# A change to a kernel

A Trainium2 kernel in raw Bass. Each change is traced through the code before it is run; then its result is given, and at the end why.

## The inputs

From the reference program:

~~~python
D_MODEL = 1024
BATCH = 1
SEQ = 1024
DEPTH = 2
N_MIXERS = 3
EPS = 1e-6
NEG_BIG = -1e30
POOL_WINDOWS = (2, 4, 8, 16)
POOL_WIDTH = 2 * D_MODEL
POOL_GROUP = POOL_WIDTH // len(POOL_WINDOWS)
ATT_GROUPS = ((128, 1), (512, 4), (2048, 16))
ATT_HEAD_DIM = 128
ATT_HEADS = D_MODEL // ATT_HEAD_DIM
ATT_WIDTH = ATT_HEADS * ATT_HEAD_DIM
ROPE_DIM = ATT_HEAD_DIM // 4
ROPE_THETA = 500000.0
RET_HEADS = 4
RET_QK_DIM = D_MODEL // RET_HEADS
RET_V_DIM = 2 * D_MODEL // RET_HEADS
RET_QK = RET_HEADS * RET_QK_DIM
RET_V = RET_HEADS * RET_V_DIM
RET_CHUNK = 128
RET_THETA = 10000.0
RET_DECAY_BASE = 5.0
N_POOL_LAYERS = len(range(0, DEPTH, N_MIXERS))
N_ATT_LAYERS = len(range(1, DEPTH, N_MIXERS))
N_RET_LAYERS = len(range(2, DEPTH, N_MIXERS))
kernel_name = "hybrid_pool_dilattn_retention_encoder"
F32 = jnp.float32
_drawn_inputs = setup_inputs
def setup_inputs(seed: int = 0) -> dict:
    key = jax.random.key(seed)
    ks = jax.random.split(key, 20)
    n_g = len(ATT_GROUPS)
    def dense(k, shape, fan_in):
        return jax.random.normal(k, shape, F32) * (fan_in ** -0.5)
    def gain(k, shape):
        return 1.0 + 0.02 * jax.random.normal(k, shape, F32)
    x = jax.random.normal(ks[0], (BATCH, SEQ, D_MODEL), F32)
    pool_norm = gain(ks[1], (N_POOL_LAYERS, D_MODEL))
    pool_w_in = dense(ks[2], (N_POOL_LAYERS, D_MODEL, 2 * POOL_WIDTH), D_MODEL)
    pool_w_group = dense(ks[3], (N_POOL_LAYERS, len(POOL_WINDOWS), POOL_GROUP, POOL_GROUP), POOL_GROUP)
    pool_scale = gain(ks[4], (N_POOL_LAYERS, POOL_WIDTH))
    pool_w_out = dense(ks[5], (N_POOL_LAYERS, POOL_WIDTH, D_MODEL), POOL_WIDTH)
    att_norm = gain(ks[6], (N_ATT_LAYERS, D_MODEL))
    att_w_in = dense(ks[7], (N_ATT_LAYERS, D_MODEL, 3 * n_g * ATT_WIDTH + ATT_WIDTH), D_MODEL)
    att_q_norm = gain(ks[8], (N_ATT_LAYERS, n_g, ATT_HEAD_DIM))
    att_k_norm = gain(ks[9], (N_ATT_LAYERS, n_g, ATT_HEAD_DIM))
    att_w_out = dense(ks[10], (N_ATT_LAYERS, ATT_WIDTH, D_MODEL), ATT_WIDTH)
    ret_norm = gain(ks[11], (N_RET_LAYERS, D_MODEL))
    ret_w_in = dense(ks[12], (N_RET_LAYERS, D_MODEL, 4 * RET_QK + 2 * RET_V), D_MODEL)
    ret_decay = (RET_DECAY_BASE + jnp.arange(RET_HEADS, dtype=F32))[None, None, :] \
        + 0.1 * jax.random.normal(ks[13], (N_RET_LAYERS, 2, RET_HEADS), F32)
    ret_w_out = dense(ks[14], (N_RET_LAYERS, RET_V, D_MODEL), RET_V)
    return {"x": x,
            "pool_norm": pool_norm, "pool_w_in": pool_w_in, "pool_w_group": pool_w_group,
            "pool_scale": pool_scale, "pool_w_out": pool_w_out,
            "att_norm": att_norm, "att_w_in": att_w_in, "att_q_norm": att_q_norm,
            "att_k_norm": att_k_norm, "att_w_out": att_w_out,
            "ret_norm": ret_norm, "ret_w_in": ret_w_in, "ret_decay": ret_decay, "ret_w_out": ret_w_out}
def setup_inputs(seed=0):
    import zlib
    import numpy as np
    out = dict(_drawn_inputs(seed))
    spreads = {}
    factors = {'pool_norm': 3.948,
     'pool_scale': 6.204,
     'att_norm': 8.0,
     'att_q_norm': 8.0,
     'att_k_norm': 8.0}
    for name, (base, spread) in spreads.items():
        noise = np.random.default_rng([zlib.crc32(name.encode()), seed]).standard_normal(out[name].shape)
        drawn = base * np.exp(spread * noise) if base else spread * noise
        out[name] = __import__('jax').numpy.asarray(drawn.astype(out[name].dtype))
    for name, factor in factors.items():
        out[name] = (out[name] * factor).astype(out[name].dtype)
    return out
~~~

## The kernel

This version passes the check below. Parts that the changes do not touch are left out, as marked.

~~~python
from contextlib import ExitStack
import concourse.bass as bass
from concourse import mybir
F32 = mybir.dt.float32
F32R = mybir.dt.float32r
I32 = mybir.dt.int32
ALU = mybir.AluOpType
ACT = mybir.ActivationFunctionType
AX_X = mybir.AxisListType.X
P = 128
EPS = 1e-6
ROPE = 32
SIDE = 64
STRIDE = (1, 4, 8)
WINDOWS = (2, 4, 8, 16)
PAD = 8
def encoder_program(nc, x, pool_norm, pool_w_in, pool_w_group, pool_scale, pool_w_out, att_norm, att_w_in,
                    att_q_norm, att_k_norm, att_w_out, ident_d, mask0_d, mask1_d, mask2_d, cos_d, sin_d,
                    edge_d, out):
    T, D = x.shape[1], x.shape[2]
    TB, KD = T // P, D // P
    PW = pool_w_out.shape[1]
    NG = len(WINDOWS)
    GB = PW // NG // P
    HD = P
    H = D // HD
    NA = len(STRIDE)
    HALF = 4
    SCALE = float(HD) ** -0.5
    TPAD = T + SIDE
    KW = T + 2 * SIDE
    NCHUNK = (H // HALF) * NA
    Q, K, V = range(3)
    PARTS = (K, V, Q)
# ... lines 35 to 38 left out
    x1_d = nc.dram_tensor("x1_spill", (T, D), F32, kind="Internal").ap()
    u_d = nc.dram_tensor("u_spill", (NA, H, P, T), F32, kind="Internal").ap()
    st_d = nc.dram_tensor("stat_spill", (NA, 2, H, T), F32, kind="Internal").ap()
    o_d = nc.dram_tensor("merged_spill", (H, P, T), F32, kind="Internal").ap()
    f_d = nc.dram_tensor("factor_spill", (NA, H, T), F32, kind="Internal").ap()
    def cols(w, j, n, k0, k):
        return w[k0 * P:(k0 + k) * P, j:j + n].rearrange("(k p) c -> p k c", p=P)
    units = []
    unit_of = {}
    def add(key, src, k, n):
        unit_of[key] = len(units)
        units.append((src, k, n))
    for g in range(NG):
        def wout_units(gg, pair):
            for i in range(2):
                add(("O", gg, pair, i), cols(w_out0, 0, D, gg * GB + 2 * pair + i, 1), 1, D)
        def wgroup_unit(pair):
            add(("M", g, pair), cols(pool_w_group[0, g], 256 * pair, 256, 0, GB), GB, 256)
        def win_unit(kind, c):
            add((kind, g, c), cols(w_in0, (g * GB + c) * P + (PW if kind == "G" else 0), P, 0, KD), KD, P)
# ... lines 59 to 72 left out
    for half in range(H // HALF):
# ... lines 74 to 80 left out
    for hf in range(2):
        for i in range(4):
            add(("Z", hf, i), cols(w_out1, hf * 512, 512, 2 * i, 2), 2, 512)
    NU = len(units)
    R0, R1, RAW = 4, 6, 2
    def slot(u):
        return u % R0 if u < UNITS0 else (u - UNITS0) % R1
    ctx = ExitStack()
    with ctx:
        def sb(name, shape, dt, stack=ctx):
            return stack.enter_context(nc.sbuf_tensor(name, shape, dt))
        sems = {}
        def sem(name):
            if name not in sems:
                sems[name] = ctx.enter_context(nc.semaphore(name))
            return sems[name]
# ... lines 97 to 117 left out
        with ExitStack() as l1:
            w1 = sb("w1", [P, R1, 2, 1024], F32R, l1)
            uf = sb("uf", [P, 6, 512], F32, l1)
# ... lines 121 to 146 left out
                yh = sb("yh", [P, H, T], F32R, ly)
                yl = sb("yl", [P, H, T], F32R, ly)
                yo = sb("yo", [P, 2, 512], F32, ly)
            fm = uf[0:HALF * TB, 0, 0:NA * P].rearrange("p (g c) -> p g c", g=NA)
            fden = uf[0:HALF * TB, 1, 0:NA * P].rearrange("p (g c) -> p g c", g=NA)
            ftot = uf[0:HALF * TB, 2, 0:P]
        pair = [ctx.enter_context(nc.psum_tensor(f"pair{i}", [P, 1024], F32)) for i in range(4)]
        def bank(i):
            return pair[i // 2][:, 512 * (i % 2):512 * (i % 2) + 512]
        def wview(u, lo):
            src, k, n = units[u]
            t = w0 if u < UNITS0 else w1
            return t[:, slot(u), 1 if lo else 0, :].rearrange("p (k c) -> p k c", k=k)
# ... lines 160 to 175 left out
        s_done, masked, p_done, ptr_done, pt_ready, pv_done, u_evac = (
            sem("s_done"), sem("masked"), sem("p_done"), sem("ptr_done"), sem("pt_ready"), sem("pv_done"),
            sem("u_evac"))
        u_out = [sem("u_out0"), sem("u_out1")]
        stT_done, st_evac, st_out = sem("stT_done"), sem("st_evac"), sem("st_out")
        f_in, f_sub, f_exp, f_ready, f_out = sem("f_in"), sem("f_sub"), sem("f_exp"), sem("f_ready"), sem("f_out")
        uf_in, merged, o_out = sem("uf_in"), sem("merged"), sem("o_out")
        yo_in = [sem("yo_in0"), sem("yo_in1")]
        yg_done, ysilu_done, y_ready, yhi_done, y_done = (sem("yg_done"), sem("ysilu_done"), sem("y_ready"),
                                                          sem("yhi_done"), sem("y_done"))
        z1_done, out_ready = sem("z1_done"), sem("out_ready")
        x1_in = [sem(f"x1_in{i}") for i in range(3)]
        out_sent = [sem(f"out_sent{i}") for i in range(3)]
# ... lines 189 to 203 left out
        before = {}
# ... lines 205 to 208 left out
        def released(job):
            kind, g = job[0], job[1]
            if kind == "U":
                return d_ready, GB * g + job[2] + 1
            if kind == "G":
                return silu_done, GB * g + job[2] + 1
            if kind == "M":
                return z_ready, GB * g + job[2] + 1
            return o_added, 2 * TB * g + TB * job[2] + job[3] + 1
        key_of = {n: key for key, n in unit_of.items()}
# ... lines 219 to 235 left out
        def mask_of(g, b):
            if g == 0:
                return mask0[:, 0 if b == 0 else (2 if b == TB - 1 else 1), :]
            return mask1[:, b % 2, :] if g == 1 else mask2[:, :]
        def key_cols(g, b):
            if g == 0:
                return P * b, 256
            if g == 1:
                return SIDE + 256 * (b // 2), 256
            return SIDE + P * b, P
        def value_blocks(g, b):
            return [(b - 1) % TB, b] if g == 0 else ([b - b % 2, b - b % 2 + 1] if g == 1 else [b])
        def tokens(t, kd, g, b, part):
            if g == 0:
                s = P * b + (SIDE if part == V else 0)
                return t[:, kd, s:s + P]
            s = b // 2 + 4 * P * (b % 2) if g == 1 else b
            return t[:, kd, s:s + STRIDE[g] * (P - 1) + 1:STRIDE[g]]
        def tile_at(t):
            return t // (3 * TB), PARTS[t // TB % 3], t % TB
        def qk_number(c, part, b):
            return 2 * TB * c + (TB if part == Q else 0) + b
        NT = NCHUNK * 3 * TB
        def attended(t):
            t -= 2
            if 0 <= t < NT and tile_at(t)[1] == Q:
                return TB * (t // (3 * TB)) + t % TB
            return None
# ... lines 264 to 274 left out
        def block_at(n):
            return n // (HALF * TB), n % HALF, n // HALF % TB
        block = ctx.enter_context(nc.Block())
        @block.sync
        def _(sp):
            for u, (src, k, n) in enumerate(units):
                if u >= RAW:
                    sp.wait_ge(w_lo, u - RAW + 1)
                sp.dma_start(raw[:, u % RAW, :].rearrange("p (k c) -> p k c", k=k), src).then_inc(raw_in[u % RAW], 16)
        @block.gpsimd
        def _(pool):
            nc.gpsimd.memset(zero[:, :], 0.0).then_inc(zero_set, 1)
            pool.wait_ge(zero_set, 1)
            for u in range(NU):
                pool.wait_ge(raw_in[u % RAW], 16 * (u // RAW + 1))
                if u < UNITS0:
                    if u >= R0:
                        pool.wait_ge(*unit_released(u - R0))
                elif u < UNITS0 + R1:
                    if u < UNITS0 + 4:
                        pool.wait_ge(m_done, GB * NG)
                    else:
                        pool.wait_ge(*unit_released(UNITS0 - 1))
                else:
                    pool.wait_ge(*unit_released(u - R1))
                w = w0 if u < UNITS0 else w1
                hi, lo = w[:, slot(u), 0, :], w[:, slot(u), 1, :]
                r = raw[:, u % RAW, :]
                nc.gpsimd.tensor_tensor(hi, r, zero[:, 0:1].to_broadcast([P, 1024]), ALU.add).then_inc(w_hi, 1)
                pool.wait_ge(w_hi, u + 1)
                nc.gpsimd.tensor_tensor(lo, r, hi.bitcast(F32), ALU.subtract).then_inc(w_lo, 1)
        @block.tensor
        def _(pe):
            def three(out, lh, ll, rh, rl, first, last):
                nc.tensor.matmul(out, lh, rh, start=first, stop=False)
                nc.tensor.matmul(out, lh, rl, start=False, stop=False)
                return nc.tensor.matmul(out, ll, rh, start=False, stop=last)
# ... lines 312 to 322 left out
            def features_by_tokens(u, pr, kdn, rh, rl, col=0, halves=(0, 1), kds=None):
                wh, wl = wview(u, False), wview(u, True)
                for kd in kds or range(kdn):
                    for hf in halves:
                        last = three(pair[pr][:, 512 * hf:512 * hf + 512], wh[:, kd, col:col + P],
                                     wl[:, kd, col:col + P], rh(kd, hf), rl(kd, hf), kd == 0, kd == kdn - 1)
                return last
            def tok(t):
                return lambda kd, hf: t[:, kd, 512 * hf:512 * hf + 512]
# ... lines 332 to 395 left out
            def transpose_qk(t):
                c, part, b = tile_at(t)
                n = qk_number(c, part, b)
                pe.wait_ge(rope_done, n + 1)
                if n:
                    pe.wait_ge(qkT_done, n)
                for h in range(HALF):
                    last = nc.tensor.transpose(bank(2)[:, P * h:P * h + P], qn[:, n % 2, P * h:P * h + P], ident[:, :])
                last.then_inc(qt_done, 1)
            def scores(n):
                c, h, b = block_at(n)
                pe.wait_ge(qkT_done, qk_number(c, Q, b) + 1)
                if n >= 2:
                    pe.wait_ge(masked, n - 1)
                k0, kn = key_cols(c % NA, b)
                nc.tensor.matmul(bank(5 + n % 2)[:, 0:kn], qT[:, b % 2, h, :], kT[:, h, k0:k0 + kn],
                                 start=True, stop=True).then_inc(s_done, 1)
            def transpose_p(n):
                c, h, b = block_at(n)
                pe.wait_ge(p_done, n + 1)
                if n >= 2:
                    pe.wait_ge(pt_ready, n - 1)
                for i in range(key_cols(c % NA, b)[1] // P):
                    last = nc.tensor.transpose(bank(3 + n % 2)[:, P * i:P * i + P], pp[:, n % 2, P * i:P * i + P],
                                               ident[:, :])
                last.then_inc(ptr_done, 1)
# ... lines 422 to 434 left out
            for t in range(NT + 3):
# ... lines 436 to 444 left out
                if attended(t) is None and attended(t - 1) is not None:
                    pe.wait_ge(qkT_done, qk_number(*tile_at(min(t - 2, NT - 1))) + 1)
                    nc.tensor.transpose(bank(2)[0:2 * HALF * TB, 0:P],
                                        stat[:, :, :, :].rearrange("p s h b -> p (s h b)"),
# ... lines 449 to 452 left out
            for h in range(H):
                u = unit_of[("Y", h)]
                pe.wait_ge(w_lo, u + 1)
                if h < 4:
                    if h == 3:
                        pe.wait_ge(u_evac, NCHUNK * TB)
                else:
                    pe.wait_ge(y_ready, 2 * (h - 3))
                last = features_by_tokens(u, h % 4, KD, tok(hTh), tok(hTl))
                last.then_inc(yg_done, 1)
            for hf in range(2):
                for tb in range(TB):
                    n = hf * TB + tb
                    if tb == 0:
                        pe.wait_ge(w_lo, unit_of[("Z", hf, 3)] + 1)
                    if n == 0:
                        pe.wait_ge(y_done, 2 * H)
                    if n >= 2:
                        pe.wait_ge(out_ready, n - 1)
                    for i in range(4):
                        u = unit_of[("Z", hf, i)]
                        for k in range(2):
                            hh = 2 * i + k
                            last = three(bank(n % 2), yh[:, hh, P * tb:P * tb + P], yl[:, hh, P * tb:P * tb + P],
                                         wview(u, False)[:, k, :], wview(u, True)[:, k, :], hh == 0, hh == H - 1)
                        if tb == TB - 1 and i < 3:
                            last.then_inc(w_used, 1)
                    last.then_inc(z1_done, 1)
        @block.vector
        def _(dve):
            steps = [0]
            def link(ins):
                steps[0] += 1
                ins.then_inc(dve_step, 1)
                dve.wait_ge(dve_step, steps[0])
            def inverse_root(v, t, y):
                link(nc.vector.tensor_scalar(y.bitcast(I32), v.bitcast(I32), -0.5, float(0x5F3759DF),
                                             ALU.mult, ALU.add))
                for _ in range(3):
                    link(nc.vector.scalar_tensor_tensor(out=t, in0=y, scalar=-0.5, in1=y, op0=ALU.mult, op1=ALU.mult))
                    link(nc.vector.tensor_tensor(t, t, v, ALU.mult))
                    link(nc.vector.scalar_tensor_tensor(out=y, in0=t, scalar=1.5, in1=y, op0=ALU.add, op1=ALU.mult))
            def add_out(g, po, tbs=range(TB)):
                for tb in tbs:
                    n = 2 * TB * g + TB * po + tb
                    dve.wait_ge(o_done, n + 1)
                    nc.vector.tensor_tensor(xs[:, tb, :], pair[pair_of[("O", g, po, tb)]][:, :], xs[:, tb, :],
                                            ALU.add).then_inc(o_added, 1)
            def norm_x(layer):
                def lows(tb):
                    n = layer * TB + tb
                    dve.wait_ge(hhi_done, n + 1)
                    nc.vector.tensor_tensor(hTl[:, :, P * tb:P * tb + P],
                                            pair[3][:, :].rearrange("p (k c) -> p k c", k=KD),
                                            hTh[:, :, P * tb:P * tb + P].bitcast(F32), ALU.subtract).then_inc(hlo_done, 1)
# ... lines 508 to 582 left out
            def fold(g, part):
                i = NA * (part == K) + g
                hr = ROPE // 2
                w = wrow[:, i, :].unsqueeze(1)
                nc.vector.tensor_tensor(cosw[:, :, :], cosb[:, g, :, :], w.to_broadcast([P, TB, ROPE]), ALU.mult)
                nc.vector.tensor_tensor(sinw[:, :, 0:hr], sinb[:, g, :, 0:hr],
                                        w[:, :, hr:].to_broadcast([P, TB, hr]), ALU.mult)
                link(nc.vector.tensor_tensor(sinw[:, :, hr:], sinb[:, g, :, hr:],
                                             w[:, :, 0:hr].to_broadcast([P, TB, hr]), ALU.mult))
            def norm_scale(t):
                n = qk_number(*tile_at(t))
                x4 = qn[:, n % 2, :].rearrange("p (h e) -> p h e", h=HALF)
                dve.wait_ge(qsq_done, n + 1)
                link(nc.vector.tensor_reduce(qss[:, :], x4, AX_X, ALU.add))
                link(nc.vector.tensor_scalar(qvar[:, :], qss[:, :], 1.0 / HD, EPS, ALU.mult, ALU.add))
                inverse_root(qvar[:, :], qtmp[:, :], qrstd[:, :])
            def norm_apply(t):
                n = qk_number(*tile_at(t))
                x4 = qn[:, n % 2, :].rearrange("p (h e) -> p h e", h=HALF)
                nc.vector.tensor_tensor(x4, bank(t % 2).rearrange("p (h e) -> p h e", h=HALF),
                                        qrstd[:, :].unsqueeze(2).to_broadcast([P, HALF, HD]),
                                        ALU.mult).then_inc(qn_done, 1)
                dve.wait_ge(qn_done, n + 1)
# ... lines 606 to 616 left out
            def row_max(n):
# ... lines 618 to 624 left out
                nc.vector.tensor_tensor_reduce(pp[:, n % 2, 0:kn], bank(5 + n % 2)[:, 0:kn], mask_of(c % NA, b), -SCALE,
                                               3e38, ALU.add, ALU.min, stat[:, 0, h, b:b + 1]).then_inc(masked, 1)
            def take_pt(n):
                c, h, b = block_at(n)
                kn = key_cols(c % NA, b)[1]
                dve.wait_ge(ptr_done, n + 1)
                if n >= 2:
                    dve.wait_ge(pv_done, n - 1)
                nc.vector.tensor_copy(pt[:, n % 2, 0:kn], bank(3 + n % 2)[:, 0:kn]).then_inc(pt_ready, 1)
            def grouped(t, g):
                if g == 0:
                    return t[:, g, :]
                return t[:, g, :].rearrange("p (r j) -> p j r", r=STRIDE[g])
            def natural(t2, g):
                return t2 if g == 0 else t2.rearrange("p (j r) -> p j r", r=STRIDE[g])
            def factors(half):
                dve.wait_ge(f_in, 16 * 2 * NA * HALF * (half + 1))
                link(nc.vector.tensor_copy(ftot, fm[:, 0, :]))
                for g in (1, 2):
                    link(nc.vector.tensor_tensor(natural(ftot, g), natural(ftot, g), grouped(fm, g), ALU.min))
                for g in range(NA):
                    link(nc.vector.tensor_tensor(grouped(fm, g), natural(ftot, g), grouped(fm, g), ALU.subtract))
                nc.vector.memset(ftot, 0.0).then_inc(f_sub, 1)
                dve.wait_ge(f_exp, half + 1)
                dve.wait_ge(f_sub, half + 1)
                for g in range(NA):
                    link(nc.vector.tensor_tensor(fden[:, g, :], fden[:, g, :], fm[:, g, :], ALU.mult))
                    link(nc.vector.tensor_tensor(natural(ftot, g), natural(ftot, g), grouped(fden, g), ALU.add))
                link(nc.vector.reciprocal(ftot, ftot))
                for g in range(NA):
                    last = nc.vector.tensor_tensor(natural(fden[:, g, :], g), grouped(fm, g), natural(ftot, g),
                                                   ALU.mult)
                last.then_inc(f_ready, 1)
            def merge(m):
                dve.wait_ge(uf_in, 16 * (NA + 1) * (m + 1))
                for g in range(NA):
                    if g == 0:
                        a, f = uf[:, 0, :], uf[:, NA, :]
                    else:
                        a = uf[:, g, :].rearrange("p (r j) -> p j r", r=STRIDE[g])
                        f = uf[:, NA + g, :].rearrange("p (j r) -> p j r", r=STRIDE[g])
                    op = nc.vector.tensor_tensor(f, a, f, ALU.mult)
                link(op)
                link(nc.vector.tensor_tensor(uf[:, NA, :], uf[:, NA, :], uf[:, NA + 1, :], ALU.add))
                nc.vector.tensor_tensor(uf[:, NA, :], uf[:, NA, :], uf[:, NA + 2, :], ALU.add).then_inc(merged, 1)
            for t in range(NT + 3):
                c, part, b = tile_at(t - 1) if 1 <= t <= NT else (0, V, 1)
                stages = []
# ... lines 673 to 680 left out
                        take_pt(tp)
                    if i < len(stages):
                        stages[i](t - 1)
                if t == 3 * TB * NA + 6:
                    factors(0)
                if 3 * TB * NA + TB <= t < 3 * TB * NA + 2 * TB:
                    merge(t - 3 * TB * NA - TB)
            factors(1)
            for i in range(2 * H):
                h, hf = i // 2, i % 2
                if i < H:
                    merge(H + i)
                dve.wait_ge(yo_in[i % 2], 16 * (i // 2 + 1))
                dve.wait_ge(ysilu_done, i + 1)
                nc.vector.tensor_tensor(yo[:, i % 2, :], yo[:, i % 2, :], pair[h % 4][:, 512 * hf:512 * hf + 512],
                                        ALU.mult).then_inc(y_ready, 1)
                dve.wait_ge(yhi_done, i + 1)
                nc.vector.tensor_tensor(yl[:, h, 512 * hf:512 * hf + 512], yo[:, i % 2, :],
                                        yh[:, h, 512 * hf:512 * hf + 512].bitcast(F32), ALU.subtract).then_inc(y_done, 1)
            for n in range(2 * TB):
                dve.wait_ge(x1_in[n % 3], 16 * (n // 3 + 1))
                dve.wait_ge(z1_done, n + 1)
                s = n % 3
                nc.vector.tensor_tensor(uf[:, s, :], bank(n % 2), uf[:, s, :], ALU.add).then_inc(out_ready, 1)
        @block.scalar
        def _(act):
            steps = [0]
            for tb in range(TB):
                act.dma_start(xs[:, tb, :], x2[P * tb:P * tb + P, :]).then_inc(xin[tb], 16)
            act.dma_start(bufG[:, :], pool_norm[0:1, :].to_broadcast([P, D])).then_inc(nw_in, 16)
            act.dma_start(ident[:, :], ident_d).then_inc(const_in, 16)
            act.dma_start(pscale[:, :], pool_scale[0].rearrange("(c p) -> p c", p=P),
                          allow_slow_non_contiguous=True).then_inc(const_in, 16)
            act.dma_start(edge[:, :, :, :].rearrange("p g a b -> p (g a b)"),
                          edge_d.to_broadcast([P, NG * 16])).then_inc(const_in, 16)
            def norm_x(layer):
                def highs(tb):
                    n = layer * TB + tb
                    act.wait_ge(xt_done, n + 1)
                    nc.scalar.activation(hTh[:, :, P * tb:P * tb + P],
                                         pair[3][:, :].rearrange("p (k c) -> p k c", k=KD),
                                         ACT.Copy).then_inc(hhi_done, 1)
# ... lines 723 to 788 left out
            def square(t):
                n = qk_number(*tile_at(t))
                act.wait_ge(proj_done, t + 1)
                if n >= 2:
                    act.wait_ge(qt_done, n - 1)
                nc.scalar.activation(qn[:, n % 2, :], bank(t % 2), ACT.Square).then_inc(qsq_done, 1)
            def take_qk(t):
                c, part, b = tile_at(t)
                n = qk_number(c, part, b)
                act.wait_ge(qt_done, n + 1)
                if part == Q:
                    if n >= 2 and TB * c + b >= 2:
                        act.wait_ge(s_done, HALF * (TB * c + b - 1))
                    dst = qT[:, b % 2, :, :]
                else:
                    if b == 0 and c:
                        act.wait_ge(s_done, HALF * TB * c)
                    dst = kT[:, :, SIDE + P * b:SIDE + P * b + P]
                i = NA * (part == K) + c % NA
                nc.scalar.activation(dst, bank(2).rearrange("p (h t) -> p h t", h=HALF), ACT.Copy,
                                     scale=wcol[:, i:i + 1]).then_inc(qkT_done, 1)
            def take_v(t):
                c, part, b = tile_at(t)
                act.wait_ge(proj_done, t + 1)
                if b == 0 and c:
                    act.wait_ge(pv_done, HALF * TB * c)
                nc.scalar.activation(vv[:, b, :], bank(t % 2), ACT.Copy).then_inc(v_done, 1)
            def exps(n):
                c, h, b = block_at(n)
                kn = key_cols(c % NA, b)[1]
                act.wait_ge(masked, n + 1)
                nc.scalar.activation(pp[:, n % 2, 0:kn], pp[:, n % 2, 0:kn], ACT.Exp, bias=stat[:, 0, h, b:b + 1],
                                     scale=-1.0, accum_out=stat[:, 1, h, b:b + 1]).then_inc(p_done, 1)
            def take_u(a):
                c, b = a // TB, a % TB
                act.wait_ge(pv_done, HALF * (a + 1))
                if a >= 2:
                    act.wait_ge(u_out[a % 2], 16 * (a // 2))
                nc.scalar.activation(uo[:, a % 2, :, :], bank(7).rearrange("p (h t) -> p h t", h=HALF),
                                     ACT.Copy).then_inc(u_evac, 1)
                act.wait_ge(u_evac, a + 1)
                h0 = HALF * (c // NA)
                act.dma_start(u_d[c % NA, h0:h0 + HALF, :, P * b:P * b + P].rearrange("h e t -> e h t"),
                              uo[:, a % 2, :, :]).then_inc(u_out[a % 2], 16)
            def take_stat(c):
                act.wait_ge(stT_done, c + 1)
                if c:
                    act.wait_ge(st_out, 16 * 2 * c)
                nc.scalar.activation(statT[:, :], bank(2)[0:2 * HALF * TB, 0:P], ACT.Copy).then_inc(st_evac, 1)
                act.wait_ge(st_evac, c + 1)
                half, g = c // NA, c % NA
                for s in range(2):
                    act.dma_start(st_d[g, s, HALF * half:HALF * half + HALF].rearrange("h (b q) -> (h b) q", q=P),
                                  statT[s * HALF * TB:(s + 1) * HALF * TB, :]).then_inc(st_out, 16)
            def load_stats(half):
                act.wait_ge(st_out, 16 * 2 * NA * (half + 1))
                for g in range(NA):
                    for s, t in enumerate((fm, fden)):
                        for h in range(HALF):
                            src = st_d[g, s, HALF * half + h].rearrange("(r t j) -> t r j", r=STRIDE[g], t=TB)
                            dst = t[TB * h:TB * h + TB, g, :].rearrange("p (r j) -> p r j", r=STRIDE[g])
                            act.dma_start(dst, src).then_inc(f_in, 16)
            def exp_factors(half):
                act.wait_ge(f_sub, half + 1)
                nc.scalar.activation(fm, fm, ACT.Exp).then_inc(f_exp, 1)
            def store_factors(half):
                act.wait_ge(f_ready, half + 1)
                for g in range(NA):
                    act.dma_start(f_d[g, HALF * half:HALF * half + HALF].rearrange("h (t q) -> (h t) q", q=P),
                                  fden[:, g, :]).then_inc(f_out, 16)
                act.wait_ge(f_out, 16 * NA * (half + 1))
            def load_merge(m):
                h, hf = m // 2, m % 2
                if m % H:
                    act.wait_ge(o_out, 16 * m)
                for g in range(NA):
                    r = STRIDE[g]
                    src = u_d[g, h].rearrange("e (r f j) -> e r f j", r=r, f=2)[:, :, hf, :]
                    act.dma_start(uf[:, g, :].rearrange("p (r j) -> p r j", r=r), src).then_inc(uf_in, 16)
                act.dma_start(uf[:, NA:2 * NA, :],
                              f_d[:, h, 512 * hf:512 * hf + 512].unsqueeze(0).to_broadcast([P, NA, 512])).then_inc(uf_in, 16)
            def store_merged(m):
                h, hf = m // 2, m % 2
                act.wait_ge(merged, m + 1)
                act.dma_start(o_d[h, :, 512 * hf:512 * hf + 512], uf[:, NA, :]).then_inc(o_out, 16)
            M0 = 3 * TB * NA
            for t in range(NT + 3):
                if 2 <= t <= NT + 1 and tile_at(t - 2)[1] != V:
                    take_qk(t - 2)
# ... lines 878 to 887 left out
                        exps(s)
                if attended(t) is None and z is not None:
                    take_stat(z // TB)
                if t == M0 + 4:
                    act.wait_ge(u_out[0], 16 * NA * TB // 2)
                    act.wait_ge(u_out[1], 16 * NA * TB // 2)
                    load_stats(0)
                if t == M0 + 6:
                    exp_factors(0)
                    store_factors(0)
                    load_merge(0)
                if M0 + TB <= t < M0 + 2 * TB:
                    m = t - M0 - TB
                    store_merged(m)
                    if m < H - 1:
                        load_merge(m + 1)
            act.wait_ge(u_out[0], 16 * NCHUNK * TB // 2)
            act.wait_ge(u_out[1], 16 * NCHUNK * TB // 2)
            act.wait_ge(o_out, 16 * H)
            load_stats(1)
            exp_factors(1)
            store_factors(1)
            load_merge(H)
            def load_yo(i):
                h, hf = i // 2, i % 2
                act.wait_ge(o_out, 16 * min(2 * H, i + 1) if i >= H else 16 * H)
                if i >= 2:
                    act.wait_ge(y_done, i - 1)
                act.dma_start(yo[:, i % 2, :], o_d[h, :, 512 * hf:512 * hf + 512]).then_inc(yo_in[i % 2], 16)
            load_yo(0)
            load_yo(1)
            for i in range(2 * H):
                h, hf = i // 2, i % 2
                if i < H:
                    store_merged(H + i)
                    if i < H - 1:
                        load_merge(H + i + 1)
                act.wait_ge(yg_done, h + 1)
                g_ps = pair[h % 4][:, 512 * hf:512 * hf + 512]
                nc.scalar.activation(g_ps, g_ps, ACT.Silu).then_inc(ysilu_done, 1)
                act.wait_ge(y_ready, i + 1)
                nc.scalar.activation(yh[:, h, 512 * hf:512 * hf + 512], yo[:, i % 2, :], ACT.Copy).then_inc(yhi_done, 1)
                if i + 2 < 2 * H:
                    load_yo(i + 2)
            def tile(t, n):
                hf, tb = n // TB, n % TB
                return t[P * tb:P * tb + P, 512 * hf:512 * hf + 512]
            act.wait_ge(y_done, 2 * H)
            for n in range(2 * TB + 1):
                if n < 2 * TB:
                    if n >= 3:
                        act.wait_ge(out_sent[n % 3], 16 * (n // 3))
                    act.dma_start(uf[:, n % 3, :], tile(x1_d, n)).then_inc(x1_in[n % 3], 16)
                if n >= 1:
                    act.wait_ge(out_ready, n)
                    act.dma_start(tile(out2, n - 1), uf[:, (n - 1) % 3, :]).then_inc(out_sent[(n - 1) % 3], 16)
            for i in range(3):
                act.wait_ge(out_sent[i], 16 * len(range(i, 2 * TB, 3)))
_INS = ["x", "pool_norm", "pool_w_in", "pool_w_group", "pool_scale", "pool_w_out", "att_norm", "att_w_in",
        "att_q_norm", "att_k_norm", "att_w_out"]
# ... lines 948 to 957 left out
    half = ROPE // 2
# ... lines 959 to 972 left out
def kernel(**inputs):
# ... lines 974 to 980 left out
    for name, a in given.items():
        arrays[f"in_{name}_dram"] = a
        args.append(nc.dram_tensor(f"in_{name}_dram", a.shape, mybir.dt.from_np(a.dtype), kind="ExternalInput").ap())
    shape = inputs["x"].shape
    args.append(nc.dram_tensor("out_dram", shape, F32, kind="ExternalOutput").ap())
# ... lines 986 to 989 left out
~~~

## The check

Each version is built for the chip and then run in the instruction-level simulator with its race detector on. The run must end, and the outputs must be finite and agree with the reference within bounds. A version can fail by a data race, a semaphore race, a deadlock, NaN or inf, wrong values, a read of memory that it has not written, or a refusal by the build. The simulator fills memory that was never written with NaN and refuses most reads of bytes that still belong to an earlier tile. The race detector takes semaphore waits and drains, with what follows from them, as order. Queue order serves between TensorE's matmuls and transposes, except in the row-tile case below; on another engine it does not order a compute instruction's write after an earlier compute instruction's read, whatever the distance. It also counts as data races, when nothing orders them, two engines on one PSUM bank and 32-partition quadrant, reads included; two matmuls from different row tiles of one tiling mode into one bank and quadrant; and two Pool instructions in which different Q7 cores both read or both write the same 16 partitions, the cores being counted from each operand's start partition. A wait on an engine's compute instruction covers its earlier compute instructions. Most reads of SBUF or PSUM bytes last written under another tensor's name are refused, padding included.

## Change 1, to the kernel above

~~~diff
--- before.py
+++ after.py
@@ -147,9 +147,13 @@
                 yh = sb("yh", [P, H, T], F32R, ly)
                 yl = sb("yl", [P, H, T], F32R, ly)
                 yo = sb("yo", [P, 2, 512], F32, ly)
-            fm = uf[0:HALF * TB, 0, 0:NA * P].rearrange("p (g c) -> p g c", g=NA)
-            fden = uf[0:HALF * TB, 1, 0:NA * P].rearrange("p (g c) -> p g c", g=NA)
-            ftot = uf[0:HALF * TB, 2, 0:P]
+            with ExitStack() as ly:
+                gate = sb("gate", [P, H, T], F32, ly)
+                mixed = sb("mixed", [P, H, T], F32, ly)
+            fm = uf[0:HALF * TB, NA, 0:NA * P].rearrange("p (g c) -> p g c", g=NA)
+            fden = uf[0:HALF * TB, NA + 1, 0:NA * P].rearrange("p (g c) -> p g c", g=NA)
+            ftot = uf[0:HALF * TB, NA + 2, 0:P]
+            uf2 = gate[:, H - 3:H, :].rearrange("p a (b c) -> p (a b) c", b=2)
         pair = [ctx.enter_context(nc.psum_tensor(f"pair{i}", [P, 1024], F32)) for i in range(4)]
         def bank(i):
             return pair[i // 2][:, 512 * (i % 2):512 * (i % 2) + 512]
@@ -179,8 +183,8 @@
         u_out = [sem("u_out0"), sem("u_out1")]
         stT_done, st_evac, st_out = sem("stT_done"), sem("st_evac"), sem("st_out")
         f_in, f_sub, f_exp, f_ready, f_out = sem("f_in"), sem("f_sub"), sem("f_exp"), sem("f_ready"), sem("f_out")
-        uf_in, merged, o_out = sem("uf_in"), sem("merged"), sem("o_out")
-        yo_in = [sem("yo_in0"), sem("yo_in1")]
+        uf_in, merged, o_out = [sem("uf_in0"), sem("uf_in1")], sem("merged"), sem("o_out")
+        o_in = [sem(f"o_in{i}") for i in range(HALF)]
         yg_done, ysilu_done, y_ready, yhi_done, y_done = (sem("yg_done"), sem("ysilu_done"), sem("y_ready"),
                                                           sem("yhi_done"), sem("y_done"))
         z1_done, out_ready = sem("z1_done"), sem("out_ready")
@@ -275,12 +279,108 @@
         def block_at(n):
             return n // (HALF * TB), n % HALF, n // HALF % TB
         block = ctx.enter_context(nc.Block())
+        v_steps = [t + 1 for t in range(NT // 2, NT) if tile_at(t)[1] == V]
+        factor_step = v_steps[0]
+        merge_at = {v_steps[2 * m + 2]: m for m in range(H)}
+        def merge_buffer(m):
+            if m < H:
+                return uf, uf_in[0], 16 * (NA + 1) * (m + 1)
+            i = m - H
+            n = i // 2 + (1 if i % 2 else H + 1)
+            return (uf, uf2)[i % 2], uf_in[i % 2], 16 * (NA + 1) * n
         @block.sync
         def _(sp):
+            def load_stats(half, groups):
+                for g in groups:
+                    sp.wait_ge(st_out, 16 * 2 * (NA * half + g + 1))
+                    for s, t in enumerate((fm, fden)):
+                        if g == 0:
+                            sp.dma_start(t[:, g, :], st_d[g, s, HALF * half:HALF * half + HALF].rearrange(
+                                "h (t j) -> (h t) j", t=TB)).then_inc(f_in, 16)
+                            continue
+                        for h in range(HALF):
+                            src = st_d[g, s, HALF * half + h].rearrange("(r t j) -> t r j", r=STRIDE[g], t=TB)
+                            dst = t[TB * h:TB * h + TB, g, :].rearrange("p (r j) -> p r j", r=STRIDE[g])
+                            sp.dma_start(dst, src).then_inc(f_in, 16)
+            def store_factors(half):
+                sp.wait_ge(f_ready, half + 1)
+                for g in range(NA):
+                    sp.dma_start(f_d[g, HALF * half:HALF * half + HALF].rearrange("h (t q) -> (h t) q", q=P),
+                                 fden[:, g, :]).then_inc(f_out, 16)
+                sp.wait_ge(f_out, 16 * NA * (half + 1))
+            def load_outputs(m):
+                h, hf = m // 2, m % 2
+                buf, arrived, _ = merge_buffer(m)
+                if m == 0:
+                    for i in range(2):
+                        sp.wait_ge(u_out[i], 16 * NA * TB // 2)
+                elif m < H:
+                    sp.wait_ge(o_out, 16 * m)
+                elif m == H:
+                    for i in range(2):
+                        sp.wait_ge(u_out[i], 16 * NCHUNK * TB // 2)
+                elif m == H + 1:
+                    sp.wait_ge(st_out, 16 * 2 * NCHUNK)
+                else:
+                    sp.wait_ge(merged, m - 1)
+                for g in range(NA):
+                    r = STRIDE[g]
+                    src = u_d[g, h].rearrange("e (r f j) -> e r f j", r=r, f=2)[:, :, hf, :]
+                    sp.dma_start(buf[:, g, :].rearrange("p (r j) -> p r j", r=r), src).then_inc(arrived, 16)
+            def load_factors(m):
+                h, hf = m // 2, m % 2
+                buf, arrived, _ = merge_buffer(m)
+                sp.dma_start(buf[:, NA:2 * NA, :],
+                             f_d[:, h, 512 * hf:512 * hf + 512].unsqueeze(0).to_broadcast([P, NA, 512])).then_inc(arrived, 16)
+            def load_merge(m):
+                load_outputs(m)
+                load_factors(m)
+            def store_merged(m):
+                h, hf = m // 2, m % 2
+                sp.wait_ge(merged, m + 1)
+                sp.dma_start(o_d[h, :, 512 * hf:512 * hf + 512], uf[:, 0, :]).then_inc(o_out, 16)
+            def exchange(*ms):
+                for m in ms:
+                    store_merged(m)
+                    load_merge(m + 1)
             for u, (src, k, n) in enumerate(units):
                 if u >= RAW:
                     sp.wait_ge(w_lo, u - RAW + 1)
                 sp.dma_start(raw[:, u % RAW, :].rearrange("p (k c) -> p k c", k=k), src).then_inc(raw_in[u % RAW], 16)
+                key = key_of[u]
+                if key == ("A", NA, V, 3):
+                    load_stats(0, range(NA))
+                    store_factors(0)
+                    load_merge(0)
+                elif key == ("A", NA, Q, 1):
+                    exchange(0)
+                elif key == ("A", NA, Q, 3):
+                    exchange(1, 2)
+                elif key == ("A", NA + 1, V, 3):
+                    exchange(3)
+                elif key == ("A", NA + 1, Q, 1):
+                    exchange(4)
+                elif key == ("A", NA + 1, Q, 3):
+                    exchange(5, 6)
+                elif key == ("A", NA + 2, V, 3):
+                    store_merged(H - 1)
+                    sp.wait_ge(o_out, 16 * H)
+                    load_stats(1, (0, 1))
+                elif key == ("Y", 5):
+                    load_outputs(H)
+                    load_stats(1, (2,))
+                    load_outputs(H + 1)
+                    store_factors(1)
+                    load_factors(H)
+                    load_factors(H + 1)
+                    load_merge(H + 2)
+                    load_merge(H + 3)
+                elif key == ("Y", 6):
+                    load_merge(H + 4)
+                    load_merge(H + 5)
+                elif key == ("Y", 7):
+                    load_merge(H + 6)
+                    load_merge(H + 7)
         @block.gpsimd
         def _(pool):
             nc.gpsimd.memset(zero[:, :], 0.0).then_inc(zero_set, 1)
@@ -453,11 +553,10 @@
             for h in range(H):
                 u = unit_of[("Y", h)]
                 pe.wait_ge(w_lo, u + 1)
-                if h < 4:
-                    if h == 3:
-                        pe.wait_ge(u_evac, NCHUNK * TB)
-                else:
-                    pe.wait_ge(y_ready, 2 * (h - 3))
+                if h == 3:
+                    pe.wait_ge(u_evac, NCHUNK * TB)
+                elif h > 3:
+                    pe.wait_ge(ysilu_done, h - 3)
                 last = features_by_tokens(u, h % 4, KD, tok(hTh), tok(hTl))
                 last.then_inc(yg_done, 1)
             for hf in range(2):
@@ -465,7 +564,7 @@
                     n = hf * TB + tb
                     if tb == 0:
                         pe.wait_ge(w_lo, unit_of[("Z", hf, 3)] + 1)
-                    if n == 0:
+                    if n == TB // 2:
                         pe.wait_ge(y_done, 2 * H)
                     if n >= 2:
                         pe.wait_ge(out_ready, n - 1)
@@ -473,6 +572,8 @@
                         u = unit_of[("Z", hf, i)]
                         for k in range(2):
                             hh = 2 * i + k
+                            if n == 0:
+                                pe.wait_ge(y_done, 2 * hh + 1)
                             last = three(bank(n % 2), yh[:, hh, P * tb:P * tb + P], yl[:, hh, P * tb:P * tb + P],
                                          wview(u, False)[:, k, :], wview(u, True)[:, k, :], hh == 0, hh == H - 1)
                         if tb == TB - 1 and i < 3:
@@ -638,7 +739,7 @@
             def natural(t2, g):
                 return t2 if g == 0 else t2.rearrange("p (j r) -> p j r", r=STRIDE[g])
             def factors(half):
-                dve.wait_ge(f_in, 16 * 2 * NA * HALF * (half + 1))
+                dve.wait_ge(f_in, 16 * 2 * (1 + (NA - 1) * HALF) * (half + 1))
                 link(nc.vector.tensor_copy(ftot, fm[:, 0, :]))
                 for g in (1, 2):
                     link(nc.vector.tensor_tensor(natural(ftot, g), natural(ftot, g), grouped(fm, g), ALU.min))
@@ -656,17 +757,20 @@
                                                    ALU.mult)
                 last.then_inc(f_ready, 1)
             def merge(m):
-                dve.wait_ge(uf_in, 16 * (NA + 1) * (m + 1))
+                buf, arrived, n = merge_buffer(m)
+                dve.wait_ge(arrived, n)
                 for g in range(NA):
                     if g == 0:
-                        a, f = uf[:, 0, :], uf[:, NA, :]
+                        a, f = buf[:, 0, :], buf[:, NA, :]
                     else:
-                        a = uf[:, g, :].rearrange("p (r j) -> p j r", r=STRIDE[g])
-                        f = uf[:, NA + g, :].rearrange("p (j r) -> p j r", r=STRIDE[g])
+                        a = buf[:, g, :].rearrange("p (r j) -> p j r", r=STRIDE[g])
+                        f = buf[:, NA + g, :].rearrange("p (j r) -> p j r", r=STRIDE[g])
                     op = nc.vector.tensor_tensor(f, a, f, ALU.mult)
                 link(op)
-                link(nc.vector.tensor_tensor(uf[:, NA, :], uf[:, NA, :], uf[:, NA + 1, :], ALU.add))
-                nc.vector.tensor_tensor(uf[:, NA, :], uf[:, NA, :], uf[:, NA + 2, :], ALU.add).then_inc(merged, 1)
+                h, hf = m // 2, m % 2
+                out = uf[:, 0, :] if m < H else mixed[:, h, 512 * hf:512 * hf + 512]
+                link(nc.vector.tensor_tensor(buf[:, NA, :], buf[:, NA, :], buf[:, NA + 1, :], ALU.add))
+                nc.vector.tensor_tensor(out, buf[:, NA, :], buf[:, NA + 2, :], ALU.add).then_inc(merged, 1)
             for t in range(NT + 3):
                 c, part, b = tile_at(t - 1) if 1 <= t <= NT else (0, V, 1)
                 stages = []
@@ -681,22 +785,34 @@
                         take_pt(tp)
                     if i < len(stages):
                         stages[i](t - 1)
-                if t == 3 * TB * NA + 6:
+                if t == factor_step:
                     factors(0)
-                if 3 * TB * NA + TB <= t < 3 * TB * NA + 2 * TB:
-                    merge(t - 3 * TB * NA - TB)
+                if t in merge_at:
+                    merge(merge_at[t])
             factors(1)
-            for i in range(2 * H):
-                h, hf = i // 2, i % 2
-                if i < H:
-                    merge(H + i)
-                dve.wait_ge(yo_in[i % 2], 16 * (i // 2 + 1))
-                dve.wait_ge(ysilu_done, i + 1)
-                nc.vector.tensor_tensor(yo[:, i % 2, :], yo[:, i % 2, :], pair[h % 4][:, 512 * hf:512 * hf + 512],
-                                        ALU.mult).then_inc(y_ready, 1)
-                dve.wait_ge(yhi_done, i + 1)
-                nc.vector.tensor_tensor(yl[:, h, 512 * hf:512 * hf + 512], yo[:, i % 2, :],
-                                        yh[:, h, 512 * hf:512 * hf + 512].bitcast(F32), ALU.subtract).then_inc(y_done, 1)
+            dve.wait_ge(pv_done, NCHUNK * TB * HALF)
+            dve.wait_ge(st_out, 16 * 2 * NCHUNK)
+            for i in range(2):
+                dve.wait_ge(u_out[i], 16 * NCHUNK * TB // 2)
+            for h in range(H):
+                if h < HALF:
+                    merge(H + 2 * h)
+                    merge(H + 2 * h + 1)
+                    dve.wait_ge(o_in[h], 16)
+                else:
+                    dve.wait_ge(merged, 2 * h + 2)
+                dve.wait_ge(ysilu_done, h + 1)
+                if h:
+                    dve.wait_ge(y_done, 2 * h)
+                for hf in range(2):
+                    half_ = slice(512 * hf, 512 * hf + 512)
+                    nc.vector.tensor_tensor(yo[:, hf, :], mixed[:, h, half_], gate[:, h, half_],
+                                            ALU.mult).then_inc(y_ready, 1)
+                for hf in range(2):
+                    half_ = slice(512 * hf, 512 * hf + 512)
+                    dve.wait_ge(yhi_done, 2 * h + hf + 1)
+                    nc.vector.tensor_tensor(yl[:, h, half_], yo[:, hf, :], yh[:, h, half_].bitcast(F32),
+                                            ALU.subtract).then_inc(y_done, 1)
             for n in range(2 * TB):
                 dve.wait_ge(x1_in[n % 3], 16 * (n // 3 + 1))
                 dve.wait_ge(z1_done, n + 1)
@@ -840,38 +956,9 @@
                 for s in range(2):
                     act.dma_start(st_d[g, s, HALF * half:HALF * half + HALF].rearrange("h (b q) -> (h b) q", q=P),
                                   statT[s * HALF * TB:(s + 1) * HALF * TB, :]).then_inc(st_out, 16)
-            def load_stats(half):
-                act.wait_ge(st_out, 16 * 2 * NA * (half + 1))
-                for g in range(NA):
-                    for s, t in enumerate((fm, fden)):
-                        for h in range(HALF):
-                            src = st_d[g, s, HALF * half + h].rearrange("(r t j) -> t r j", r=STRIDE[g], t=TB)
-                            dst = t[TB * h:TB * h + TB, g, :].rearrange("p (r j) -> p r j", r=STRIDE[g])
-                            act.dma_start(dst, src).then_inc(f_in, 16)
             def exp_factors(half):
                 act.wait_ge(f_sub, half + 1)
                 nc.scalar.activation(fm, fm, ACT.Exp).then_inc(f_exp, 1)
-            def store_factors(half):
-                act.wait_ge(f_ready, half + 1)
-                for g in range(NA):
-                    act.dma_start(f_d[g, HALF * half:HALF * half + HALF].rearrange("h (t q) -> (h t) q", q=P),
-                                  fden[:, g, :]).then_inc(f_out, 16)
-                act.wait_ge(f_out, 16 * NA * (half + 1))
-            def load_merge(m):
-                h, hf = m // 2, m % 2
-                if m % H:
-                    act.wait_ge(o_out, 16 * m)
-                for g in range(NA):
-                    r = STRIDE[g]
-                    src = u_d[g, h].rearrange("e (r f j) -> e r f j", r=r, f=2)[:, :, hf, :]
-                    act.dma_start(uf[:, g, :].rearrange("p (r j) -> p r j", r=r), src).then_inc(uf_in, 16)
-                act.dma_start(uf[:, NA:2 * NA, :],
-                              f_d[:, h, 512 * hf:512 * hf + 512].unsqueeze(0).to_broadcast([P, NA, 512])).then_inc(uf_in, 16)
-            def store_merged(m):
-                h, hf = m // 2, m % 2
-                act.wait_ge(merged, m + 1)
-                act.dma_start(o_d[h, :, 512 * hf:512 * hf + 512], uf[:, NA, :]).then_inc(o_out, 16)
-            M0 = 3 * TB * NA
             for t in range(NT + 3):
                 if 2 <= t <= NT + 1 and tile_at(t - 2)[1] != V:
                     take_qk(t - 2)
@@ -888,56 +975,35 @@
                         exps(s)
                 if attended(t) is None and z is not None:
                     take_stat(z // TB)
-                if t == M0 + 4:
-                    act.wait_ge(u_out[0], 16 * NA * TB // 2)
-                    act.wait_ge(u_out[1], 16 * NA * TB // 2)
-                    load_stats(0)
-                if t == M0 + 6:
+                if t == factor_step:
                     exp_factors(0)
-                    store_factors(0)
-                    load_merge(0)
-                if M0 + TB <= t < M0 + 2 * TB:
-                    m = t - M0 - TB
-                    store_merged(m)
-                    if m < H - 1:
-                        load_merge(m + 1)
             act.wait_ge(u_out[0], 16 * NCHUNK * TB // 2)
             act.wait_ge(u_out[1], 16 * NCHUNK * TB // 2)
+            act.wait_ge(st_out, 16 * 2 * NCHUNK)
             act.wait_ge(o_out, 16 * H)
-            load_stats(1)
+            for h in range(HALF):
+                act.dma_start(mixed[:, h, :], o_d[h]).then_inc(o_in[h], 16)
             exp_factors(1)
-            store_factors(1)
-            load_merge(H)
-            def load_yo(i):
-                h, hf = i // 2, i % 2
-                act.wait_ge(o_out, 16 * min(2 * H, i + 1) if i >= H else 16 * H)
-                if i >= 2:
-                    act.wait_ge(y_done, i - 1)
-                act.dma_start(yo[:, i % 2, :], o_d[h, :, 512 * hf:512 * hf + 512]).then_inc(yo_in[i % 2], 16)
-            load_yo(0)
-            load_yo(1)
-            for i in range(2 * H):
-                h, hf = i // 2, i % 2
-                if i < H:
-                    store_merged(H + i)
-                    if i < H - 1:
-                        load_merge(H + i + 1)
-                act.wait_ge(yg_done, h + 1)
-                g_ps = pair[h % 4][:, 512 * hf:512 * hf + 512]
-                nc.scalar.activation(g_ps, g_ps, ACT.Silu).then_inc(ysilu_done, 1)
-                act.wait_ge(y_ready, i + 1)
-                nc.scalar.activation(yh[:, h, 512 * hf:512 * hf + 512], yo[:, i % 2, :], ACT.Copy).then_inc(yhi_done, 1)
-                if i + 2 < 2 * H:
-                    load_yo(i + 2)
+            def load_x1(n):
+                if n >= 3:
+                    act.wait_ge(out_sent[n % 3], 16 * (n // 3))
+                act.dma_start(uf[:, n % 3, :], tile(x1_d, n)).then_inc(x1_in[n % 3], 16)
             def tile(t, n):
                 hf, tb = n // TB, n % TB
                 return t[P * tb:P * tb + P, 512 * hf:512 * hf + 512]
-            act.wait_ge(y_done, 2 * H)
+            for h in range(H):
+                act.wait_ge(yg_done, h + 1)
+                if h == H - 3:
+                    act.wait_ge(merged, 2 * H)
+                    for n in range(2):
+                        load_x1(n)
+                nc.scalar.activation(gate[:, h, :], pair[h % 4][:, :], ACT.Silu).then_inc(ysilu_done, 1)
+                for hf in range(2):
+                    act.wait_ge(y_ready, 2 * h + hf + 1)
+                    nc.scalar.activation(yh[:, h, 512 * hf:512 * hf + 512], yo[:, hf, :], ACT.Copy).then_inc(yhi_done, 1)
             for n in range(2 * TB + 1):
-                if n < 2 * TB:
-                    if n >= 3:
-                        act.wait_ge(out_sent[n % 3], 16 * (n // 3))
-                    act.dma_start(uf[:, n % 3, :], tile(x1_d, n)).then_inc(x1_in[n % 3], 16)
+                if 2 <= n < 2 * TB:
+                    load_x1(n)
                 if n >= 1:
                     act.wait_ge(out_ready, n)
                     act.dma_start(tile(out2, n - 1), uf[:, (n - 1) % 3, :]).then_inc(out_sent[(n - 1) % 3], 16)
~~~

### Trace

1. Hunks in order.
   - Allocation: new `gate` and `mixed` (`[P, H, T]`, 32 KiB per partition each) in a fresh stack beside the `yh`/`yl`/`yo` stack; `fm`, `fden`, `ftot` move to `uf` slots 3, 4, 5; `uf2` views `gate[:, 5:8]`.
   - Semaphores: `uf_in` becomes a pair, `yo_in` goes, `o_in` (4) arrives.
   - SP: `load_stats`, `store_factors`, `load_merge` and `store_merged` move here from ACT, interleaved with the weight units.
   - PE, Y loop: for h > 3 the wait becomes `ysilu_done >= h - 3`. PE, Z loop: `y_done >= 16` moves from n = 0 to n = 4, and n = 0 waits `2 * hh + 1` per head.
   - DVE: new count in `factors`, buffers in `merge`, merge steps, and a y loop over `mixed` and `gate`.
   - ACT: the moved blocks go; loads of `mixed`; Silu writes `gate` in SBUF; `load_x1(0)` and `load_x1(1)` come early.

2. Aliasing: do `gate` and `mixed` damage `yh` and `yl`? The `ly` stack closes before the new one opens, so `gate` should lie on `yh` and `mixed` on `yl`, with `yo` beyond both. For head h, DVE reads `mixed[:, h]` and `gate[:, h]` into `yo` and signals `y_ready`. ACT waits `y_ready >= 2h+hf+1` before it writes `yh[:, h, half]`. DVE waits `yhi_done >= 2h+hf+1` before it writes `yl`. Each half is consumed before its bytes take the other name, so the overlay is ordered. `yo` is rewritten for h+1 only after `y_done >= 2(h+1)`, which follows ACT's reads through `yhi_done`.

3. Older attention data below: DVE waits `pv_done`, `st_out` and both `u_out` before the first write into `mixed`; ACT waits `u_out`, `st_out` and `o_out` before its DMAs into `mixed`. SP writes `uf2` at m = 9 after the `u_out` totals (384 each, waited at m = 8) and `st_out >= 192`. These close the printed users of the region; the layout in the lines left out is not needed further.

4. `uf2` against `gate[:, 5:8]`: merges 9, 11, 13, 15 use it. ACT has `if h == H - 3: act.wait_ge(merged, 2 * H)` before gate 5 is written, so all sixteen merges are over. The same wait covers `uf[:, 0]` and `uf[:, 1]` for `load_x1`.

5. Counts. `f_in`: g = 0 gives 2 DMAs, g = 1 and 2 give 8 each, 18 × 16 = 288 per half; the wait is 16·2·(1+2·4) = 288 per half. `uf_in[0]`: 64 per load, m = 0 waits 64, m = 7 waits 512, m = 8 (i = 0, n = 9) waits 576, m = 14 (n = 12) waits 768. `uf_in[1]`: m = 9 waits 64, m = 15 waits 256. A reload m ≥ 10 waits `merged >= m - 1`, meaning merge m-2, the last user of that buffer, is over. Prefixes are exact because the next load follows the merge that did the waiting.

6. Does SP starve the weights into a deadlock? NT = 144. V tiles 80..87, 104..111 and 128..135 give `factor_step` = 81 and merges at 83, 85, 87, 105, 107, 109, 111, 129. After unit `("A", 3, V, 3)` SP waits for `st_out` 96 (chunk 2 statistics, around t = 74) and `f_ready` (t = 81); the K and V units these steps use are already issued. `exchange(0)` needs t = 83, `exchange(1, 2)` needs t = 85 and 87, all before Q tile 88. `exchange(3)` needs t = 105 with V of chunk 4 issued; `store_merged(7)` needs t = 129 with V of chunk 5 issued. At `("Y", 5)` SP needs attention finished and merges 8 and 9; at Y6 merges 10 and 11; at Y7 merges 12 and 13, which need only gates 0 and 1. No cycle follows from the printed lines.

7. `fm` in slots 3..5: `load_outputs(8)` writes slots 0..2 while factors run, and `load_factors(8)` follows `f_out`. No overlap. In `merge` with m < 8, `out` is `uf[:, 0]`, whose read as `a` is covered by `link(op)`.

8. Y-loop PSUM: PE at h = 4 writes `pair[0]` after `ysilu_done >= 1`; h = 7 writes `pair[3]` after `ysilu_done >= 4`. Each increment stands for one whole 1024-column Silu, so the previous tenant h-4 has been read. DVE no longer reads these pairs. Closed.

9. Z-loop PSUM: who still reads banks 0 and 1 when Z starts? `bank(n % 2)` lies in `pair[0]`: bank 0 is its columns 0..511. The last Y tenant of `pair[0]` is h = 4, and its reader is ACT: `nc.scalar.activation(gate[:, h, :], pair[h % 4][:, :], ACT.Silu)` with h = 4, which makes `ysilu_done` 5. Before the change n = 0 waited `y_done >= 16`, which covered that read. Now the first matmul into bank 0 (n = 0, hh = 0, start) waits `pe.wait_ge(y_done, 2 * hh + 1)` = 1.

10. Which other waits might carry `ysilu_done >= 5` to PE? Its own previous ones stop at 4 (h = 7). ACT's order after gate 3 is the two `yh` copies of head 3, each waiting on `y_ready` (7 and 8), and only then gate 4; nothing puts gate 4 before count 4. `y_done >= 1` comes from head 0.

11. The wait `w_lo >= unit_of[("Z", 0, 3)] + 1` goes through Pool and SP. SP issues Z units after `load_merge(15)`, which waits `merged >= 14`, that is merge 13, in DVE's h = 2 pass before it waits for gate 2; this carries `ysilu_done` 2. Pool also waits on the release of the unit six earlier, which would be Y5 if the Y units directly precede the Z ones; `unit_released` is left out. What frees a weight slot is PE's own use of it, and PE's Y5 waited only `ysilu_done >= 2`. Nothing printed reaches 5.

12. Later heads: hh = 4 waits `y_done >= 9`, which does imply gate 4, but hh = 0..3 have by then started bank 0 and accumulated twelve matmuls. So PE's write of bank 0 and ACT's read of the same bank, all quadrants, are unordered. The Trainium skill's PSUM page says two engines on one bank and quadrant raise a collision and the hardware does not arbitrate. If PE gets there first, Y4's gate input is also overwritten.

13. Remaining Z reads: n = 1..3 use token blocks below 512, covered by the odd counts up to 15; n = 4 waits 16 before the second half. Bank 1 is first written at n = 1, after count 15, so only bank 0 is exposed. `def tile` stands before the loop that calls `load_x1`, so the name resolves.

14. Weighing: the aliasing, the counts and SP's order all close. The weakened wait at n = 0 leaves ACT's Silu of head 4 on `pair[0]` unordered with PE's first Z matmuls on bank 0, whatever the schedule. A race report there is the expected first failure; wrong values would be the consequence on a schedule where PE gets ahead. The residual doubt is the hidden `unit_released`.

Verdict before the run: it fails with a data race (chance of passing: 10 in 100).

### Result

The version failed with a data race.

~~~text
PsumBankConflict: PSUM bank conflict (core 0): PE WRITE(pair0) and the earlier Activation READ(pair0) both use PSUM bank 0, partitions 0-31, and nothing orders them: the earlier instruction is Activation instruction #692 and engine PE is only synchronized with Activation instructions through #689.
Prior Instruction I-18227 : ACT Activation wait:S[yg_done]>=5 out=[dt.float32@gate_set+4096:[[8192, 128], [1, 1024]]] in=[dt.float32@pair0_set:[[1024, 128], [1, 1024]], 0, 1, 0] func=ActivationFunctionType.Silu  update:S[ysilu_done]++1
Current Instruction I-10755 :  PE Matmult wait:S[y_done]>=1 out=[dt.float32@pair0_set:[[1024, 128], [1, 512]]] in=[dt.float32r@w1_set+4096:[[12288, 128], [1, 512]], dt.float32r@yh_set:[[8192, 128], [1, 128]]] start_tensor_calc=True stop_tensor_calc=False tile_size=(128, 128) tile_position=(0, 0) 
~~~

## Trying a fix

Steps 9 to 12 found it: PE's matmul waits only `S[y_done]>=1`, while Activation #692 is the head 4 Silu reading `pair0` (`S[yg_done]>=5`) and PE is synchronized only through #689. The first Z write needs `ysilu_done` at 5.

~~~diff
--- before.py
+++ after.py
@@ -565,4 +565,6 @@
                     if tb == 0:
                         pe.wait_ge(w_lo, unit_of[("Z", hf, 3)] + 1)
+                    if n == 0:
+                        pe.wait_ge(ysilu_done, H - 3)
                     if n == TB // 2:
                         pe.wait_ge(y_done, 2 * H)
~~~

H - 3 is 5, the count after the head 4 Silu, so both banks of `pair[0]` are free before the first Z matmul. That Silu needs `yg_done` 5 and the copies of head 3, none of which waits on Z, so no cycle arises. The per-head waits stay. The remaining risk is a later fault hidden so far, in gates 5 to 7, the early `load_x1` calls or the Z reads; the printed waits appear to cover these. Chance of passing: 88 in 100.

The patched version passed the check.

The passing run confirms that PE lacked only `ysilu_done` 5 before the first Z matmul. It does not prove each other hunk alone, and the patched version was not run on a chip. The patch cures the fault and keeps the per-head `y_done` waits. It gives up only starting Z before the Silu of head 4 is complete, which bank 0 forbids anyway. The same wait inside the `hh` loop, at n = 0 and hh = 0, would serve as well.

## Why change 1 failed

The rule is in the check text: two engines on one PSUM bank and 32-partition quadrant, when nothing orders them, count as a data race, reads included; the Trainium skill's PSUM page says that on the chip an overlapping TensorE write and ScalarE read on one bank and quadrant raise an error and mostly give wrong read data. In the passing kernel `if n == 0: pe.wait_ge(y_done, 2 * H)` covered this read.

A run on the chip could therefore give wrong values if the two overlap, or if PE overwrites Y4 first (not run).

The trace in hindsight. The forecast of the trace was right. Steps 9, 10 and 12 decided it, and they hold. Step 11 rested partly on the left-out `unit_released` and unit order, and said so. The result settles that doubt: no wait through Pool or SP carried gate 4 to PE. The patched version supports the conclusions of steps 2 to 8, since the aliasing, counts and SP order stand there unchanged.

To carry over. When a change splits one full wait before a matmul loop into per-operand waits, check what else the full wait covered: here, the last reader of the PSUM bank that the first matmul reuses.
